# A change to a kernel

A Trainium2 kernel in raw Bass. Each change is traced through the code before it is run; then its result is given, and at the end why.

## The inputs

From the reference program:

~~~python
D_MODEL = 1024
BATCH = 1
SEQ = 256
DEPTH = 2
GRID_W = 64
MEM_LEN = 256
HEAD_DIM = 64
DA_HEADS = 4
DA_VDIM = 2 * HEAD_DIM
DA_QK = DA_HEADS * 2 * HEAD_DIM
DA_V = DA_HEADS * DA_VDIM
Q_BLOCK = 128
NA_HEADS = 8
NA_W = NA_HEADS * HEAD_DIM
NA_WIN_ROWS = 8
NA_WIN_COLS = 16
NA_QCOLS = 16
NA_KCOLS = 32
SC_W = 512
SC_K = 3
N_BRANCH = 3
BRANCH_W = 512
IN_SPLITS = (DA_QK, DA_QK, DA_V, NA_W, NA_W, NA_W, SC_W, SC_W, SC_W, N_BRANCH * D_MODEL)
IN_COLS = 7680
XA_HEADS = 4
XA_DIM = D_MODEL // XA_HEADS
D_FF = 2816
FFN_K = 3
ROPE_THETA = 10000.0
LN_EPS = 1e-5
D_MIX = D_MODEL
GLA_HEADS = 4
GLA_DK = 64
GLA_DV = 128
GLA_QK = GLA_HEADS * GLA_DK
GLA_WIDTH = GLA_HEADS * GLA_DV
GLA_LOWRANK = 16
GLA_TAU = 16.0
GLA_CHUNK = 64
SSD_HEADS = 8
SSD_HEADDIM = 64
SSD_WIDTH = SSD_HEADS * SSD_HEADDIM
SSD_GROUPS = 2
SSD_STATE = 64
SSD_BC = SSD_GROUPS * SSD_STATE
SSD_CONV = 4
SSD_CONV_DIM = SSD_WIDTH + 2 * SSD_BC
SSD_CHUNK = 128
D_FF_2 = 3584
N_EXPERTS = 8
TOP_K = 2
EPS = 1e-6
def setup_inputs(seed=0):
    out = dict(first_inputs(seed))
    for name, value in second_inputs(seed + 1).items():
        if name != "x":
            out[name + "_2"] = value
    return out
def setup_inputs(seed=0):
    import zlib
    import numpy as np
    out = dict(_drawn_inputs(seed))
    spreads = {}
    factors = {'lam_q1': 3.766,
     'lam_q2': 4.191,
     'lam_k2': 5.825,
     'subln_g': 8.0,
     'rpb': 8.0,
     'ffn_conv_b': 7.385,
     'norm1_w_2': 3.745,
     'gla_a_b_2': 5.076,
     'gla_norm_w_2': 8.0,
     'conv_b_2': 6.269,
     'ssd_norm_w_2': 26.762,
     'norm2_w_2': 3.473,
     'final_norm_w_2': 23.072,
     'd_skip_2': 30.057}
    for name, (base, spread) in spreads.items():
        noise = np.random.default_rng([zlib.crc32(name.encode()), seed]).standard_normal(out[name].shape)
        drawn = base * np.exp(spread * noise) if base else spread * noise
        out[name] = __import__('jax').numpy.asarray(drawn.astype(out[name].dtype))
    for name, factor in factors.items():
        out[name] = (out[name] * factor).astype(out[name].dtype)
    return out
~~~

## The kernel

This version passes the check below. Parts that the changes do not touch are left out, as marked.

~~~python
import math
from contextlib import ExitStack, contextmanager
import numpy as np
import concourse.bass as bass
from concourse import mybir
F32 = mybir.dt.float32
F32R = mybir.dt.float32r
ALU = mybir.AluOpType
ACT = mybir.ActivationFunctionType
AX = mybir.AxisListType
P = 128
TOK = 256
D = 1024
KD = D // P
DEPTH = 2
ALPHA = (2.0 * DEPTH) ** 0.25
SLOTS = 9
CH = 2048
CW = CH // KD
FF1, FF2 = 2816, 3584
# ... lines 21 to 23 left out
WK = CH // EC
# ... lines 25 to 30 left out
FIRST = {(kind, s): 2 * n for n, (kind, s) in enumerate(EXPERT_PARTS)}
# ... lines 32 to 38 left out
    def __init__(self, eng, own, given=()):
        self.eng, self.own, self.last = eng, own, own
        self.here, self.followed = {s.name: 1 for s in given}, set()
    def now(self, sem):
        return self.here.get(sem.name, 0)
    def bump(self, sem, by=1):
        self.followed.add(sem.name)
        self.here[sem.name] = self.here.get(sem.name, 0) + by
    def next(self, sem, by=1):
        self.bump(sem, by)
        return self.now(sem)
    def count(self, sem):
        self.last = sem if sem is not None else self.own
        self.bump(self.last)
        return self.last
# ... lines 54 to 67 left out
A_LNG, A_LNB, A_SUB, A_SCW, A_FF, A_LAM0, A_LAM1, A_LAMV = 0, 24, 48, 49, 61, 149, 150, 151
A_ALL = A_LAMV + 256
B_N1, B_N2, B_ADA, B_AB, B_GN, B_CW, B_CB, B_DTB, B_ALOG, B_DS, B_SN = 0, 8, 16, 64, 66, 67, 91, 97, 105, 113, 117
B_ALL = B_SN + 4
# ... lines 72 to 104 stand in the diff
BAD = []
def program(nc, io):
    w_in, w_branch, w_mix, xa_q, xa_kv, xa_o, ffn_in, ffn_out = (
        io[n] for n in ("w_in", "w_branch", "w_mix_out", "xa_q", "xa_kv", "xa_o", "ffn_w_in", "ffn_w_out"))
    with ExitStack() as ctx:
# ... lines 110 to 113 left out
        def sem(name):
            return ctx.enter_context(nc.semaphore(name))
        def tiles(ap, k):
            return ap.rearrange("p (k t) -> p k t", k=k)
# ... lines 118 to 122 left out
        xT = sb("xT", KD, TOK)
        work = sb("work", 2 * CH)
        yT = tiles(work[:, 0:CH], KD)
        merged = tiles(work[:, CH:2 * CH], KD)
        bias = work[:, 0:3072].rearrange("p (h j c) -> p h j c", h=8, j=6)
# ... lines 128 to 132 left out
        kb = sb("kb", 4, TOK)
        gates = sb("gates", 24, TOK)
        flat = gates[:, :, :].rearrange("p n t -> p (n t)")
# ... lines 136 to 142 left out
        par = sb("par", A_ALL)
        par2 = [par[:, l * B_ALL:(l + 1) * B_ALL] for l in range(DEPTH)]
        std = sb("std", TOK)
# ... lines 146 to 151 left out
        mods = sb("mods", DEPTH, 48)
# ... lines 153 to 197 left out
        ident = const[:, C_ID:C_ID + P]
# ... lines 199 to 201 left out
        eps1, eps2, one = (const[:, c:c + 1] for c in (C_EPS1, C_EPS2, C_ONE))
        banks = ctx.enter_context(nc.psum_tensor("bank", [P, 8, 512], F32))
        bank = [banks[:, b, :] for b in range(8)]
# ... lines 205 to 217 left out
        seg = flat[:, CH:2 * CH].rearrange("p (c h t) -> p c h t", c=2, h=8)
# ... lines 219 to 224 stand in the diff
        esilu, eact = flat[:, 0:EC], flat[:, 1024:1024 + EC]
        both = tiles(bank[6], ETILES)
        slots = const[:, C_IOTA:C_IOTA + P]
        w_loaded = [sem(f"w_loaded{s}") for s in range(6)]
        w_used = [sem(f"w_used{s}") for s in range(6)]
        bank_full = [sem(f"bank_full{b}") for b in range(8)]
        bank_free = [sem(f"bank_free{b}") for b in range(8)]
# ... lines 232 to 241 stand in the diff
        heads_ready, merged_ready, lam_dot, lam_exp = sem("heads_ready"), sem("merged_ready"), sem("lam_dot"), sem("lam_exp")
        sub_squares, sub_std, gates_ready = sem("sub_squares"), sem("sub_std"), sem("gates_ready")
# ... lines 244 to 251 left out
        down_done, x_hi_ready, x_lo_ready = sem("down_done"), sem("x_hi_ready"), sem("x_lo_ready")
# ... lines 253 to 268 left out
        chunk_hi, chunk_lo, chunk_done, src_ready, src_hi, src_lo = (
            sem(n) for n in ("chunk_hi", "chunk_lo", "chunk_done", "src_ready", "src_hi", "src_lo"))
# ... lines 271 to 317 left out
        def _(sp):
# ... lines 319 to 342 left out
            for l in range(DEPTH):
                with f.trip(LAYERS[l]):
                    parts = [(w_in[l], c) for c in range(6)]
# ... lines 346 to 352 stand in the diff
                        if (l, i) == (0, 1):
# ... lines 354 to 390 left out
        def _(pool):
# ... lines 392 to 396 left out
            pool.wait_ge(x_hi_ready, 1)
            pool.dma_start(memT[:, :, :], kpn(io["memT"])).then_inc(mem_in, 16)
            for l in range(DEPTH):
                src = io["rpb"][l].rearrange("h j i -> (h j i)")
# ... lines 401 to 407 stand in the diff
                w, c = io["ada_w_2"][n // 24], n % 24
                pool.dma_start(tiles(ring_tail[:, n % 3, :], KD), kpn(w)[:, :, c * CW:(c + 1) * CW]).then_inc(ada_loaded[n % 3], 16)
            for l in range(DEPTH):
                with f.trip(LAYERS[l]):
# ... lines 412 to 414 left out
                    pool.dma_start(par[:, :], io["par1"][l]).then_inc(par_in, 16)
                    for side in range(2):
                        for h in range(8):
                            at = io["windows"][l, :, h, 1 - side:7 - side, 63:127]
# ... lines 419 to 426 stand in the diff
            f.bump(x_ready)
            for l in range(DEPTH):
# ... lines 429 to 436 left out
        def _(pe):
# ... lines 438 to 448 left out
            def piece(t, pieces, ready):
                if t == 6:
                    pe.wait_ge(ready, f.next(ready))
                elif t % 2 == 0:
                    pe.wait_ge(pieces, f.next(pieces))
# ... lines 454 to 477 left out
            def three_normed(b, i, mixer=False):
                def before(p, t, j):
                    ready = (x_hi_ready, x_lo_ready, None)[p]
                    if ready is not None and t % 2 == 0 and j == 0:
                        pe.wait_ge(ready, pieces_of(ready))
                three(b, i, xs, order=passes(range(KD), (0,)) + passes(range(6), (2,)) + passes(range(KD), (1,)) + passes((6, 7), (2,)),
                      before=before, mixer=mixer)
# ... lines 485 to 498 left out
            def modulation(at, folds, first, full=False):
                for n in folds:
                    for j in range(2):
                        ins = nc.tensor.matmul(bank[at][:, 2 * (n - first) + j:2 * (n - first) + j + 1], fold(n)[:, j * P:(j + 1) * P], one,
                                               start=True, stop=True)
                if full:
                    ins.then_inc(mods_full, 1)
            def taken(b):
                pe.wait_ge(bank_free[b], f.now(bank_free[b]))
            def mean_piece(q, at=5):
                for t in (2 * q, 2 * q + 1):
                    mm(bank[at][:, 0:TOK], ones[:, :], yT[:, t, :], t == 0, t == KD - 1,
                       mean_ready if t == KD - 1 else None)
            def var_piece(q, at=4):
# ... lines 513 to 528 stand in the diff
                open_bank(b)
# ... lines 530 to 599 left out
            for l in range(DEPTH):
                with f.trip(LAYERS[l]):
# ... lines 602 to 661 left out
                    def late(sem, value, t0):
                        def before(p, t, j):
                            if (p, t, j) == (0, t0, 0):
                                pe.wait_ge(sem, value)
# ... lines 666 to 686 stand in the diff
                        for m in range(2):
# ... lines 688 to 701 left out
                                       probsT[:, n % 2, m, t, :], t == 0, t == 1, bank_full[b] if j and t else None)
# ... lines 703 to 708 stand in the diff
                    turn_probs(1, 4)
                    taken(3)
# ... lines 711 to 723 left out
                    for n in range(4):
                        if n == 0:
# ... lines 726 to 752 stand in the diff
                    pe.wait_ge(mods_taken, DEPTH + 2)
                three_normed(0, 0, mixer=True)
# ... lines 755 to 912 left out
                else:
                    pe.wait_ge(router_in, 16)
# ... lines 915 to 921 stand in the diff
# ... lines 922 to 1040 left out
        def _(dve):
# ... lines 1042 to 1046 left out
            def take(b, dst, src=None):
                dve.wait_ge(bank_full[b], f.next(bank_full[b]))
                v.tensor_copy(dst, pairs(b) if src is None else src).then_inc(f.count(bank_free[b]), 1)
            def norm_centre(at=5):
                dve.wait_ge(mean_ready, f.next(mean_ready))
                for q in range(4):
                    y = yT[:, 2 * q:2 * q + 2, :]
                    v.tensor_tensor(y, y, spread(bank[at][:, 0:TOK], 2), ALU.subtract).then_inc(f.count(centred), 1)
            def low_part(l, i):
                n, at = (4 if 30 <= i < 42 else 8) * CW, SLOT_OF[i % 4]
                dve.wait_ge(chunk_hi, CHUNKS * l + i + 1)
                v.tensor_tensor(ring_low[:, at, 0:n], ring(at)[:, 0:n], highs[i % 3][:, 0:n].bitcast(F32), ALU.subtract).then_inc(chunk_lo, 1)
# ... lines 1059 to 1063 left out
            def normed(src, gains, biases=None, halves=(x_hi, x_lo), covered=None):
                hi, lo = halves
                dve.wait_ge(std_ready, f.next(std_ready))
                v.reciprocal(std[:, :], std[:, :]).then_inc(f.count(inv_ready), 1)
                if covered is not None:
                    covered()
                dve.wait_ge(inv_ready, f.now(inv_ready))
                for k in range(KD):
                    v.scalar_tensor_tensor(yT[:, k, :], src[:, k, :], gains[:, k:k + 1], std[:, :],
                                           ALU.mult, ALU.mult).then_inc(f.count(scaled if k % 2 else vector_step), 1)
                for q in range(4 if biases is not None else 0):
                    dve.wait_ge(x_hi_ready, f.next(x_hi_ready))
# ... lines 1076 to 1081 stand in the diff
                v.tensor_copy(mods[:, l, at:at + width], bank[b][:, column:column + width]).then_inc(mods_taken, 1)
# ... lines 1083 to 1118 left out
            def split_low(which, i, n, order=None):
                dve.wait_ge(ffn_hi, ffn_base[which] + (i if order is None else order) + 1)
                if i == 3 * n - 1:
                    dve.wait_ge(ffn_done, ffn_base[which] + i + 2 - DEPTH_HI)
                v.tensor_tensor(ffn_low(i, n), ring(ffn_slot(i, n)), w_hi[:, i % DEPTH_HI, :].bitcast(F32), ALU.subtract).then_inc(ffn_lo, 1)
# ... lines 1124 to 1135 left out
            norm_centre()
            low_part(0, 0)
# ... lines 1138 to 1143 stand in the diff
                        dve.wait_ge(par_in, f.next(par_in, 16))
                        lv = par[:, A_LAMV:A_LAMV + 256].rearrange("p (a b d) -> p a b d", a=2, b=2)
# ... lines 1146 to 1234 left out
                    for n in range(4):
                        for br in range(3):
# ... lines 1237 to 1244 left out
                            if br:
                                dve.wait_ge(f.last, f.now(f.last))
                                m = merged[:, 2 * n:2 * n + 2, :]
                                v.tensor_tensor(m, m, dst, ALU.add).then_inc(f.count(src_ready if br == 2 else vector_step), 1)
                            if br == 0 and n:
                                mix_low(n - 1)
# ... lines 1251 to 1279 stand in the diff
                    take(2, ka[:, 0:2, :])
                    low_part(l, 55)
# ... lines 1282 to 1290 left out
                    for h in range(4):
                        b, part = 2 + h % 2, slice(2 * h, 2 * h + 2)
                        f.bump(bank_full[b])
                        dve.wait_ge(src_hi, 12 * l + 9 + h)
# ... lines 1295 to 1311 stand in the diff
                        dve.wait_ge(gate_full[p], f.next(gate_full[p]))
# ... lines 1313 to 1317 left out
                        for j in range(2):
                            v.scalar_tensor_tensor(conva[:, p, j, 1:TOK], g[:, j, 0:TOK - 1], ffp[:, 4 * j:4 * j + 1],
                                                   conva[:, p, j, 1:TOK], ALU.mult, ALU.add).then_inc(f.count(vector_step), 1)
                        dve.wait_ge(f.last, f.now(f.last))
                        for j in range(2):
# ... lines 1323 to 1329 stand in the diff
                        else:
# ... lines 1331 to 1348 stand in the diff
            def add_gated(l, which, n, b, done):
# ... lines 1350 to 1668 left out
        def _(eng):
            f = Follow(eng, scalar_step, free)
            a = nc.scalar
            def take(b, dst, src=None):
                eng.wait_ge(bank_full[b], f.next(bank_full[b]))
                a.copy(dst, tiles(bank[b][:, :], 2) if src is None else src).then_inc(f.count(bank_free[b]), 1)
# ... lines 1675 to 1681 left out
            def high_part(l, i):
                n, at = (4 if 30 <= i < 42 else 8) * CW, SLOT_OF[i % 4]
                loads[at] += 16
                eng.wait_ge(w_loaded[at], loads[at])
                if i >= 3:
                    eng.wait_ge(chunk_done, CHUNKS * l + i - 2)
                elif l:
                    eng.wait_ge(*((folded, 12 * l), (down_done, 10 * l + 1), (ffn_summed, 4 * l - 3))[i])
                a.copy(highs[i % 3][:, 0:n], ring(at)[:, 0:n]).then_inc(chunk_hi, 1)
# ... lines 1691 to 1701 left out
            def kept(biases):
                for k in range(KD):
                    ins = a.activation(xT[:, k, :], yT[:, k, :], ACT.Identity, bias=biases[:, k:k + 1])
                ins.then_inc(f.count(x_ready), 1)
            def norm(eps, src, before, each=True, at=4, covered=(None, None), more=False, same=False, between=()):
# ... lines 1707 to 1717 left out
                eng.wait_ge(var_ready, f.next(var_ready))
                a.activation(std[:, :], bank[at][:, 0:TOK], ACT.Sqrt, bias=eps).then_inc(f.count(std_ready), 1)
                if covered[1] is not None:
# ... lines 1721 to 1726 stand in the diff
                    for k in (2 * q, 2 * q + 1):
                        ins = a.activation(dst[:, k, :], yT[:, k, :], ACT.Identity, bias=biases[:, k:k + 1])
                    ins.then_inc(f.count(done if q == 3 else pieces), 1)
# ... lines 1730 to 1765 left out
            norm(eps1, yT, centred, covered=(lambda: high_part(0, 1), None))
# ... lines 1767 to 1772 stand in the diff
                    f.bump(bank_free[4])
# ... lines 1774 to 1822 left out
                    for c in range(12):
# ... lines 1824 to 1828 left out
                        if c in (2, 5, 8):
# ... lines 1830 to 1845 stand in the diff
# ... lines 1846 to 1866 left out
# ... lines 1867 to 1875 stand in the diff
                    dense(l, silu_conv, FF1 // CW, 12 * l, 12)
                    for i in range(3):
                        if l + 1 < DEPTH:
# ... lines 1879 to 1890 stand in the diff
            f.bump(x_ready, -1)
            for l in range(DEPTH):
# ... lines 1893 to 1979 left out
                else:
                    def high(e, c, done):
                        if done > 0:
# ... lines 1983 to 1989 stand in the diff
                    a.activation(pair[:, 0:2], pair[:, 0:2], ACT.Exp).then_inc(f.count(pair_exp), 1)
# ... lines 1991 to 2003 left out
                    def outputs():
                        for n in range(2):
                            a.copy(ye_hi[:, n * 512:(n + 1) * 512], bank[4 + n]).then_inc(ye_ready, 1)
# ... lines 2007 to 2045 left out
                    with eng.If(eng.value_load(crowded[0:1, 0:1], min_val=0, max_val=1) > 0):
# ... lines 2047 to 2053 stand in the diff
    for m in range(P):
# ... lines 2055 to 2113 left out
        for at, value in ((B_N1, columns(np.asarray(i["norm1_w_2"])[l])), (B_N2, columns(np.asarray(i["norm2_w_2"])[l])),
                          (B_ADA, columns(np.asarray(i["ada_b_2"])[l])), (B_AB, columns(np.asarray(i["gla_a_b_2"])[l])),
                          (B_GN, columns(np.asarray(i["gla_norm_w_2"])[l])), (B_CW, columns(np.asarray(i["conv_w_2"])[l])),
                          (B_CB, columns(np.asarray(i["conv_b_2"])[l])), (B_DTB, rows(np.asarray(i["dt_bias_2"])[l])),
                          (B_ALOG, rows(np.asarray(i["a_log_2"])[l])),
                          (B_DS, columns(np.repeat(np.asarray(i["d_skip_2"])[l], 64))),
# ... lines 2120 to 2126 left out
def kernel(**inputs):
# ... lines 2128 to 2131 left out
    io = {n: nc.dram_tensor(f"in_{n}", a.shape, F32, kind="ExternalInput").ap() for n, a in arrays.items()}
    io["out"] = nc.dram_tensor("outT", (D, TOK), F32, kind="ExternalOutput").ap()
    io["windows"] = nc.dram_tensor("windows", (DEPTH, 64, 8, 7, 127), F32, kind="Internal").ap()
# ... lines 2135 to 2137 left out
~~~

## The check

Each version is built for the chip and then run in the instruction-level simulator with its race detector on. The run must end, and the outputs must be finite and agree with the reference within bounds. A version can fail by a data race, a semaphore race, a deadlock, NaN or inf, wrong values, a read of memory that it has not written, or a refusal by the build. The simulator fills memory that was never written with NaN and refuses most reads of bytes that still belong to an earlier tile.

## Change 1, to the kernel above

~~~diff
--- before.py
+++ after.py
@@ -72,33 +72,33 @@
 LAYER1 = {
     "act_hi_ready0": 6, "act_hi_ready1": 5, "act_ready0": 6, "act_ready1": 5, "ada_loaded0": 64, "ada_loaded1": 64,
     "ada_loaded2": 64, "ada_loaded3": 32, "ada_loaded4": 48, "ada_loaded5": 32, "ada_loaded6": 48, "ada_loaded7": 48,
-    "ada_loaded8": 48, "bank_free0": 20, "bank_free1": 19, "bank_free2": 15, "bank_free3": 15, "bank_free4": 12,
-    "bank_free5": 11, "bank_free6": 14, "bank_free7": 14, "bank_full0": 20, "bank_full1": 19, "bank_full2": 15,
-    "bank_full3": 15, "bank_full4": 12, "bank_full5": 11, "bank_full6": 14, "bank_full7": 14, "bias_in": 256,
-    "centred": 12, "conv_ready0": 6, "conv_ready1": 5, "down_done": 10, "exp_ready": 20, "ffn_loaded0": 96,
+    "ada_loaded8": 48, "bank_free0": 19, "bank_free1": 18, "bank_free2": 16, "bank_free3": 16, "bank_free4": 12,
+    "bank_free5": 11, "bank_free6": 14, "bank_free7": 14, "bank_full0": 19, "bank_full1": 18, "bank_full2": 16,
+    "bank_full3": 16, "bank_full4": 12, "bank_full5": 11, "bank_full6": 14, "bank_full7": 14, "bias_in": 256,
+    "conv_ready0": 6, "conv_ready1": 5, "down_done": 10, "exp_ready": 20, "ffn_loaded0": 96,
     "ffn_loaded1": 96, "ffn_loaded2": 96, "ffn_loaded3": 80, "ffn_loaded4": 80, "ffn_loaded5": 80, "ffn_summed": 4,
     "fold_step": 0, "folded": 12, "gate_full0": 6, "gate_full1": 5, "gates_ready": 12, "heads_ready": 1,
-    "inv_ready": 3, "lam_dot": 1, "lam_exp": 1, "mean_ready": 3, "mixer_in": 2,
+    "inv_ready": 3, "lam_dot": 1, "lam_exp": 1, "mixer_in": 2,
     "mod_ready": 24, "mod_scaled": 24, "par_in": 16, "peak_ready": 20, "probs_ready": 20, "product_ready0": 6,
-    "product_ready1": 5, "scalar_step": 2, "scaled": 12, "silu_ready0": 6, "silu_ready1": 5,
-    "squares_ready": 12, "src_ready": 5, "std_ready": 3, "sub_squares": 1, "sub_std": 1, "summed": 4, "up_full0": 6,
-    "up_full1": 5, "var_ready": 3, "vector_step": 164, "w_loaded0": 240, "w_loaded1": 240, "w_loaded3": 256,
+    "product_ready1": 5, "scalar_step": 2, "silu_ready0": 6, "silu_ready1": 5,
+    "src_ready": 5, "std_ready": 3, "y_turned": 12, "x_turned": 12, "xn_first": 6, "xn_second": 6, "sub_squares": 1, "sub_std": 1, "summed": 4, "x_half": 3, "up_full0": 6,
+    "up_full1": 5, "var_ready": 3, "vector_step": 182, "w_loaded0": 240, "w_loaded1": 240, "w_loaded3": 256,
     "w_loaded4": 256, "w_used0": 21, "w_used1": 21, "w_used2": 6, "w_used3": 21, "w_used4": 21, "w_used5": 5,
-    "x_hi_ready": 12, "x_lo_ready": 12, "x_pieces": 6, "x_ready": 3,}
+    "x_hi_ready": 12, "x_lo_ready": 12, "x_ready": 3,}
 LAYER1B = {
     "act_hi_ready0": 6, "act_hi_ready1": 5, "act_ready0": 6, "act_ready1": 5, "ada_loaded0": 64, "ada_loaded1": 64,
     "ada_loaded2": 64, "ada_loaded3": 32, "ada_loaded4": 48, "ada_loaded5": 32, "ada_loaded6": 48, "ada_loaded7": 48,
-    "ada_loaded8": 48, "bank_free0": 20, "bank_free1": 19, "bank_free2": 15, "bank_free3": 15, "bank_free4": 12,
-    "bank_free5": 11, "bank_free6": 14, "bank_free7": 14, "bank_full0": 20, "bank_full1": 19, "bank_full2": 15,
-    "bank_full3": 15, "bank_full4": 12, "bank_full5": 11, "bank_full6": 14, "bank_full7": 14, "bias_in": 256,
-    "centred": 12, "conv_ready0": 6, "conv_ready1": 5, "down_done": 10, "exp_ready": 20, "ffn_loaded0": 96,
+    "ada_loaded8": 48, "bank_free0": 19, "bank_free1": 18, "bank_free2": 16, "bank_free3": 16, "bank_free4": 12,
+    "bank_free5": 11, "bank_free6": 14, "bank_free7": 14, "bank_full0": 19, "bank_full1": 18, "bank_full2": 16,
+    "bank_full3": 16, "bank_full4": 12, "bank_full5": 11, "bank_full6": 14, "bank_full7": 14, "bias_in": 256,
+    "conv_ready0": 6, "conv_ready1": 5, "down_done": 10, "exp_ready": 20, "ffn_loaded0": 96,
     "ffn_loaded1": 96, "ffn_loaded2": 96, "ffn_loaded3": 80, "ffn_loaded4": 80, "ffn_loaded5": 80, "ffn_summed": 4,
     "fold_step": 0, "folded": 12, "gate_full0": 6, "gate_full1": 5, "gates_ready": 12, "heads_ready": 1,
-    "inv_ready": 3, "lam_dot": 1, "lam_exp": 1, "mean_ready": 3, "mixer_in": 2,
+    "inv_ready": 3, "lam_dot": 1, "lam_exp": 1, "mixer_in": 2,
     "mod_ready": 24, "mod_scaled": 24, "par_in": 16, "peak_ready": 20, "probs_ready": 20, "product_ready0": 6,
-    "product_ready1": 5, "scalar_step": 2, "scaled": 12, "silu_ready0": 6, "silu_ready1": 5,
-    "squares_ready": 12, "src_ready": 5, "std_ready": 3, "sub_squares": 1, "sub_std": 1, "summed": 4, "up_full0": 6,
-    "up_full1": 5, "var_ready": 3, "vector_step": 160, "w_loaded0": 240, "w_loaded1": 240, "w_loaded3": 256,
+    "product_ready1": 5, "scalar_step": 2, "silu_ready0": 6, "silu_ready1": 5,
+    "src_ready": 5, "std_ready": 3, "y_turned": 12, "x_turned": 12, "xn_first": 6, "xn_second": 6, "sub_squares": 1, "sub_std": 1, "summed": 4, "x_half": 2, "up_full0": 6,
+    "up_full1": 5, "var_ready": 3, "vector_step": 178, "w_loaded0": 240, "w_loaded1": 240, "w_loaded3": 256,
     "w_loaded4": 256, "w_used0": 21, "w_used1": 21, "w_used2": 6, "w_used3": 21, "w_used4": 21, "w_used5": 5,
     "x_hi_ready": 8, "x_lo_ready": 8, "x_pieces": 3, "x_ready": 3,}
 LAYERS = (LAYER1, LAYER1B)
@@ -219,6 +219,13 @@
         xw = kb[:, 0:2, :].rearrange("p k t -> p (k t)")
         dtraw, dtabs, dt, aexp, wtail = (small[:, c:c + n] for c, n in ((0, 16), (16, 16), (32, 16), (48, 8), (56, 8)))
         logit, best, placef, pair = small[:, 0:16], small[:, 16:32], small[:, 32:48], small[:, 48:56]
+        stats = std[:, 0:48].rearrange("p (j q s) -> p j q s", j=2, q=4)
+        moments = std[:, 48:52].rearrange("p (j c) -> p j c", j=2)
+        dev, rinv, shift = (std[:, c:c + 2] for c in (52, 54, 56))
+        xn = tiles(flat[:, 0:CH], 2)
+        mix_banks, xa_banks, ffn_banks = (((4, 5), (6, 7)), (4, 6, 5, 7)), (((4, 5), (6, 7)), (2, 3, 4, 5)), (((0, 1), (3, 4)), (5, 6, 7, 4))
+        def feature(k, out_of):
+            return bank[out_of[k // 2]][:, (k % 2) * TOK:(k % 2 + 1) * TOK]
         htok = work[:, CH:2 * CH].rearrange("p (t d) -> p t d", t=2)
         share = small[:, 57:58]
         select, weigh = (tiles(kb[:, i, :], 2) for i in range(2))
@@ -232,10 +239,11 @@
         tensor_step, vector_step, scalar_step, pool_step = (sem(n + "_step") for n in ("tensor", "vector", "scalar", "pool"))
         inputs_in, mem_in, par_in, bias_in, par2_in = (sem(n) for n in ("inputs_in", "mem_in", "par_in", "bias_in", "par2_in"))
         windows_out, const_in = sem("windows_out"), sem("const_in")
-        x_ready, y_ready, mean_ready, centred = sem("x_ready"), sem("y_ready"), sem("mean_ready"), sem("centred")
-        x_pieces, y_pieces = sem("x_pieces"), sem("y_pieces")
+        x_ready, mean_ready, centred = sem("x_ready"), sem("mean_ready"), sem("centred")
+        x_pieces = sem("x_pieces")
         squares_ready, var_ready, std_ready = sem("squares_ready"), sem("var_ready"), sem("std_ready")
         summed, added, inv_ready, scaled = (sem(n) for n in ("summed", "added", "inv_ready", "scaled"))
+        y_turned, x_turned, xn_first, xn_second, x_half = (sem(n) for n in ("y_turned", "x_turned", "xn_first", "xn_second", "x_half"))
         answer_ready = sem("answer_ready")
         mixer_in, peak_ready, exp_ready, probs_ready = (
             sem("mixer_in"), sem("peak_ready"), sem("exp_ready"), sem("probs_ready"))
@@ -346,7 +354,8 @@
                     for k in range(24):
                         parts.append((w_in[l], 6 + k if k < 12 else 18 + gate_rows(k) // 2))
                     parts += [(w_branch[l, b], n) for n in range(4) for b in (2, 0, 1)]
-                    parts += [(w_mix[l], n) for n in range(4)] + [(xa_kv[l], n) for n in range(4)] + [(xa_q[l], n) for n in range(4)]
+                    parts += [(w_mix[l], n) for n in range(4)]
+                    parts += [(w, n) for first in (0, 2) for w in (xa_kv[l], xa_q[l]) for n in (first, first + 1)]
                     parts += [(xa_kv[l], n) for n in range(4, 8)] + [(xa_o[l], n) for n in range(4)]
                     for i, (w, c) in enumerate(parts):
                         load(kpn(w)[:, :, c * CW:(c + 1) * CW], SLOT_OF[i % 4])
@@ -401,7 +410,6 @@
                 pool.dma_start(io["windows"][l].rearrange("c h j i -> c (h j i)"),
                                bass.AP(src.tensor, src.offset, [[0, 64], [1, 8 * 7 * 127]])).then_inc(windows_out, 16)
             pool.wait_ge(windows_out, 16 * DEPTH)
-            f.bump(mean_ready)
             def fetch(n, first):
                 if n >= first + 3:
                     pool.wait_ge(folded, n - 2)
@@ -419,8 +427,8 @@
                             src = bass.AP(at.tensor, at.offset, [[8 * 7 * 127 - 1, 64], [127, 6], [1, 64]])
                             pool.wait_ge(chunk_done, CHUNKS * l + 3 + (8 * side + h) * 10 // 16)
                             pool.dma_start(bias[64 * side:64 * side + 64, h], src).then_inc(bias_in, 16)
-                    pool.wait_ge(mean_ready, f.now(mean_ready) + 2)
-                    f.bump(mean_ready, 3)
+                    pool.wait_ge(y_turned, f.now(y_turned) + 8)
+                    f.bump(y_turned, 12)
                     for n in range(12 * l, 12 * l + 12):
                         fetch(n, 12 * l)
             pool.wait_ge(x_ready, f.now(x_ready) + 1)
@@ -513,16 +521,34 @@
                 pe.wait_ge(squares_ready, f.next(squares_ready))
                 for t in (2 * q, 2 * q + 1):
                     mm(bank[at][:, 0:TOK], ones[:, :], squares[:, t, :], t == 0, t == KD - 1, var_ready if t == KD - 1 else None)
+            def flipped(out, src, done=None):
+                ins = nc.tensor.transpose(out, src, ident)
+                if done is not None:
+                    ins.then_inc(f.count(done), 1)
+                elif spent:
+                    ins.then_inc(f.count(w_used[spent.pop()]), 1)
+            def piece_turned(q, into):
+                for j in range(2):
+                    for t in range(2):
+                        at = (q % 2) * TOK + t * P
+                        flipped(bank[into[j][q // 2]][:, at:at + P], yT[:, 2 * q + t, j * P:(j + 1) * P], y_turned if j and t else None)
+            def turned_back(out_of):
+                for h in range(2):
+                    pe.wait_ge(xn_first, f.next(xn_first))
+                    pe.wait_ge(xn_second, f.next(xn_second))
+                    for k in range(4 * h, 4 * h + 4):
+                        for j in range(2):
+                            flipped(feature(k, out_of)[:, j * P:(j + 1) * P], xn[:, j, k * P:(k + 1) * P], x_turned if k % 2 and j else None)
             def idle_products(n, b=7):
                 for _ in range(n):
                     nc.tensor.matmul(bank[b][:, :], zeros[:, 0:P], zeros[:, :], start=True, stop=True)
-            def norm_var(at=4, idle=(5, 8), rest=None):
-                idle_products(idle[0])
+            def norm_var(at=4, idle=(5, 8), rest=None, b=7):
+                idle_products(idle[0], b)
                 for q in range(4):
                     var_piece(q, at)
                 if rest is not None:
                     rest()
-                idle_products(idle[1])
+                idle_products(idle[1], b)
             def turn_probs(u, n):
                 pe.wait_ge(probs_ready, f.next(probs_ready))
                 b = 4 + u % 2
@@ -666,21 +692,26 @@
                         return before
                     pe.wait_ge(src_lo, 8 * l + 6)
                     three(0, 42, xs, order=passes(range(6)) + passes((6, 7)), before=late(src_lo, 8 * l + 7, 6))
+                    for b in range(4, 8):
+                        taken(b)
                     for n in range(1, 4):
                         three(n, 42 + n, xs)
+                        taken(n - 1)
+                        piece_turned(n - 1, mix_banks[0])
                     mem = (mem_hi, mem_lo)
+                    def last_piece(p, t, j):
+                        if (p, t, j) == (0, 4, 0):
+                            taken(3)
+                            piece_turned(3, mix_banks[0])
+                    def back_within(p, t, j):
+                        if (p, t, j) == (0, 4, 0):
+                            turned_back(mix_banks[1])
                     pe.wait_ge(src_lo, 8 * l + 8)
-                    three(0, 46, mem)
-                    taken(3)
-                    for q in range(4):
-                        mean_piece(q)
-                    three(1, 47, mem)
-                    for q in range(4):
-                        var_piece(q)
-                    three(2, 48, mem)
-                    three(3, 49, mem)
-                    three_normed(0, 50)
-                    three(1, 51, xs)
+                    three(2, 46, mem, before=last_piece)
+                    three(3, 47, mem, before=back_within)
+                    three_normed(0, 48)
+                    three(1, 49, xs)
+                    three(2, 50, mem)
                     def memory_scores(u):
                         b = u % 2
                         open_bank(b)
@@ -703,6 +734,7 @@
                     taken(1)
                     memory_scores(0)
                     memory_scores(1)
+                    three(3, 51, mem)
                     three(2, 52, xs)
                     turn_probs(0, 4)
                     three(3, 53, xs)
@@ -726,27 +758,36 @@
                             three(0, 58, xs, order=passes(range(4)) + passes(range(4, 8)), before=late(bank_free[3], values_in, 4))
                         else:
                             three(n, 58 + n, xs)
+                        if n == 1:
+                            for b in range(4, 8):
+                                taken(b)
                         if n:
                             taken(n - 1)
-                            mean_piece(n - 1)
+                            piece_turned(n - 1, xa_banks[0])
                     taken(3)
-                    mean_piece(3)
-                    norm_var()
+                    piece_turned(3, xa_banks[0])
+                    idle_products(7, 1)
+                    turned_back(xa_banks[1])
+                    idle_products(2, 1)
                     folds = range(12 * l, 12 * l + 12)
                     def first_columns():
                         pe.wait_ge(folded, 12 * (l + 1))
                         modulation(2, folds[0:5], 12 * l)
                     ffn(l, FF1 // CW, first_columns)
+                    f.bump(var_ready, 3)
                     modulation(2, folds[5:8], 12 * l)
                     for q in range(4):
                         pe.wait_ge(summed, f.next(summed))
-                        mean_piece(q, 3)
-                    modulation(2, folds[8:10], 12 * l)
-                    norm_var(idle=(0, 8), rest=lambda: modulation(2, folds[10:12], 12 * l, True))
+                        piece_turned(q, ffn_banks[0])
+                    modulation(2, folds[8:12], 12 * l, True)
+                    idle_products(3)
+                    turned_back(ffn_banks[1])
+                    if l + 1 < DEPTH:
+                        idle_products(2, 1)
             for l in range(DEPTH):
                 if l == 0:
                     pe.wait_ge(mods_taken, DEPTH)
-                    norm_var()
+                    norm_var(b=1)
                 else:
                     modulation(3, range(29, 33), 24)
                     norm_var(0, (0, 8), lambda: modulation(3, range(33, 36), 24, True))
@@ -915,7 +956,7 @@
                     w = router_w
                     open_bank(0)
                     for t in range(KD):
-                        piece(t, y_pieces, y_ready)
+                        piece(t, x_pieces, x_pieces)
                         for j in range(2):
                             mm(bank[0][:, 8 * j:8 * j + 8], yT[:, t, j * P:(j + 1) * P], w[:, t, :], (t, j) == (0, 0), t == KD - 1,
                                bank_full[0] if (j, t) == (1, KD - 1) else None, skip_group_check=True)
@@ -1076,6 +1117,38 @@
                     for k in (2 * q, 2 * q + 1):
                         v.scalar_tensor_tensor(lo[:, k, :], yT[:, k, :], biases[:, k:k + 1], hi[:, k, :].bitcast(F32),
                                                ALU.add, ALU.subtract).then_inc(f.count(x_lo_ready if k % 2 else vector_step), 1)
+            def piece_moments(q, into):
+                dve.wait_ge(y_turned, f.next(y_turned))
+                for j in range(2):
+                    src = bank[into[j][q // 2]][:, (q % 2) * TOK:(q % 2 + 1) * TOK]
+                    v.bn_stats(stats[:, j, q, :], src).then_inc(f.count(vector_step), 1)
+            def inverted():
+                dve.wait_ge(f.last, f.now(f.last))
+                for j in range(2):
+                    v.bn_aggr(moments[:, j, :], std[:, 24 * j:24 * j + 24]).then_inc(f.count(var_ready if j else vector_step), 1)
+                dve.wait_ge(std_ready, f.next(std_ready))
+                v.reciprocal(rinv, dev).then_inc(f.count(vector_step), 1)
+                dve.wait_ge(f.last, f.now(f.last))
+                v.scalar_tensor_tensor(shift, moments[:, :, 0], -1.0, rinv, ALU.mult, ALU.mult).then_inc(f.count(inv_ready), 1)
+            def first_normalised(into):
+                dve.wait_ge(inv_ready, f.now(inv_ready))
+                for h in range(2):
+                    v.tensor_scalar(xn[:, 0, 512 * h:512 * h + 512], bank[into[0][h]][:, :], rinv[:, 0:1], shift[:, 0:1],
+                                    ALU.mult, ALU.add).then_inc(f.count(xn_first), 1)
+            def lows(gains, biases, out_of, halves):
+                hi, lo = halves
+                for q in range(4):
+                    dve.wait_ge(x_hi_ready, f.next(x_hi_ready))
+                    if q < 2:
+                        for k in (2 * q, 2 * q + 1):
+                            v.tensor_scalar(xT[:, k, :], feature(k, out_of), gains[:, k:k + 1], biases[:, k:k + 1],
+                                            ALU.mult, ALU.add).then_inc(f.count(vector_step), 1)
+                        dve.wait_ge(f.last, f.now(f.last))
+                    else:
+                        kept_in = (x_half, x_ready)[q - 2]
+                        dve.wait_ge(kept_in, f.next(kept_in))
+                    part = slice(2 * q, 2 * q + 2)
+                    v.tensor_tensor(lo[:, part, :], xT[:, part, :], hi[:, part, :].bitcast(F32), ALU.subtract).then_inc(f.count(x_lo_ready), 1)
             def mods_take(n, l, at, width, b):
                 column = at if l else 0
                 dve.wait_ge(mods_full, n)
@@ -1138,6 +1211,7 @@
             normed(yT, eln[:, 0:8], eln[:, 8:16], xs)
             low_part(0, 1)
             low_part(0, 2)
+            f.bump(x_ready)
             for l in range(DEPTH):
                 with f.trip(LAYERS[l]):
                     def mix_lambda():
@@ -1251,29 +1325,36 @@
                             if c == 11:
                                 mix_low(3)
                             low_part(l, 33 + c)
-                    dve.wait_ge(x_ready, 3 * l + 1)
+                    if l == 0:
+                        dve.wait_ge(x_ready, 1)
                     for n in range(4):
+                        if n:
+                            piece_moments(n - 1, mix_banks[0])
                         dve.wait_ge(bank_full[n], f.next(bank_full[n]))
                         residual(n, n, bank_free[n])
-                        low_part(l, 45 + n)
+                        if n < 3:
+                            low_part(l, 45 + n)
                         if n == 0:
                             dve.wait_ge(src_hi, 12 * l + 8)
                             v.tensor_tensor(mem_lo[:, :, :], memT[:, :, :], mem_hi[:, :, :].bitcast(F32), ALU.subtract).then_inc(src_lo, 1)
-                    take(0, qb[:, 0:2, :])
-                    norm_centre()
+                    piece_moments(3, mix_banks[0])
+                    inverted()
+                    first_normalised(mix_banks[0])
+                    low_part(l, 48)
+                    take(2, qb[:, 0:2, :])
+                    lows(par[:, A_LNG:A_LNG + 8], par[:, A_LNB:A_LNB + 8], mix_banks[1], xs)
                     low_part(l, 49)
-                    take(1, qb[:, 2:4, :])
-                    normed(yT, par[:, A_LNG:A_LNG + 8], par[:, A_LNB:A_LNB + 8], xs, lambda: low_part(l, 50))
+                    take(3, qb[:, 2:4, :])
+                    low_part(l, 50)
+                    take(0, qa[:, 0:2, :])
                     low_part(l, 51)
-                    for n in (2, 3):
-                        take(n, kb[:, 2 * (n % 2):2 * (n % 2) + 2, :])
+                    take(1, qa[:, 2:4, :])
                     low_part(l, 52)
-                    for n in range(2):
-                        take(n, qa[:, 2 * n:2 * n + 2, :])
-                        if n == 0:
-                            low_part(l, 53)
+                    take(2, kb[:, 0:2, :])
                     peaks(0, 1.0 / 16)
                     peaks(1, 1.0 / 16)
+                    low_part(l, 53)
+                    take(3, kb[:, 2:4, :])
                     normalise(0, False)
                     normalise(1, False)
                     low_part(l, 54)
@@ -1295,17 +1376,20 @@
                         v.tensor_tensor(xs[1][:, part, :], pairs(b), xs[0][:, part, :].bitcast(F32), ALU.subtract).then_inc(f.count(bank_free[b]), 1)
                         if h == 1:
                             low_part(l, 60)
-                    dve.wait_ge(x_ready, 3 * l + 2)
                     for n in range(4):
+                        if n:
+                            piece_moments(n - 1, xa_banks[0])
                         dve.wait_ge(bank_full[n], f.next(bank_full[n]))
                         residual(n, n, bank_free[n])
                         if n == 0:
                             low_part(l, 61)
                         if n == 2:
                             split_low(l, 0, FF1 // CW)
-                    norm_centre()
-                    split_low(l, 1, FF1 // CW)
-                    normed(yT, par[:, A_LNG + 8:A_LNG + 16], par[:, A_LNB + 8:A_LNB + 16])
+                            split_low(l, 1, FF1 // CW)
+                    piece_moments(3, xa_banks[0])
+                    inverted()
+                    first_normalised(xa_banks[0])
+                    lows(par[:, A_LNG + 8:A_LNG + 16], par[:, A_LNB + 8:A_LNB + 16], xa_banks[1], (x_hi, x_lo))
                     def form(p, i):
                         v.tensor_copy(ffp[:, :], par[:, bass.ds(i * 8 + A_FF, 8)]).then_inc(f.count(vector_step), 1)
                         dve.wait_ge(f.last, f.now(f.last))
@@ -1323,7 +1407,6 @@
                             v.scalar_tensor_tensor(conva[:, p, j, 0:TOK - 1], g[:, j, 1:TOK], ffp[:, 4 * j + 2:4 * j + 3],
                                                    conva[:, p, j, 0:TOK - 1], ALU.mult, ALU.add).then_inc(f.count(conv_ready[p] if j else vector_step), 1)
                     dense(l, form, FF1 // CW, 12 * l, 12)
-                    dve.wait_ge(x_ready, f.now(x_ready) + 3)
                     for i in range(2):
                         if l + 1 < DEPTH:
                             low_part(l + 1, i)
@@ -1331,18 +1414,19 @@
                             mixer_low(0, i)
                     for n in range(4):
                         dve.wait_ge(ffn_summed, f.next(ffn_summed))
+                        if n:
+                            piece_moments(n - 1, ffn_banks[0])
                         residual(n, 4 + n, summed)
+                    piece_moments(3, ffn_banks[0])
+                    inverted()
+                    first_normalised(ffn_banks[0])
+                    mods_take(l + 1, 0, 24 * l, 24, 2)
                     if l + 1 < DEPTH:
+                        lows(par[:, A_LNG + 16:A_LNG + 24], par[:, A_LNB + 16:A_LNB + 24], ffn_banks[1], xs)
                         low_part(l + 1, 2)
                     else:
+                        f.bump(x_ready)
                         mixer_low(0, 2)
-                    norm_centre(3)
-                    def behind_inverse():
-                        mods_take(l + 1, 0, 24 * l, 24, 2)
-                    if l + 1 < DEPTH:
-                        normed(yT, par[:, A_LNG + 16:A_LNG + 24], par[:, A_LNB + 16:A_LNB + 24], xs, behind_inverse)
-                    else:
-                        normed(yT, par[:, A_LNG + 16:A_LNG + 24], covered=behind_inverse)
             def rms_gain(l, which, done=None):
                 v.scalar_tensor_tensor(gain[:, :], mods[:, l, 24 * which + 8:24 * which + 16], 1.0,
                                        par2[l][:, 8 * which:8 * which + 8], ALU.add, ALU.mult).then_inc(f.count(done), 1)
@@ -1721,6 +1805,21 @@
                     covered[1]()
                 if not more:
                     a.preload_act_table(ACT.Silu if eps is eps2 else ACT.Exp)
+            def second_normalised(eps, into):
+                a.preload_act_table(ACT.Sqrt)
+                eng.wait_ge(var_ready, f.next(var_ready))
+                a.activation(dev, moments[:, :, 1], ACT.Sqrt, bias=eps).then_inc(f.count(std_ready), 1)
+                eng.wait_ge(inv_ready, f.next(inv_ready))
+                for h in range(2):
+                    a.activation(xn[:, 1, 512 * h:512 * h + 512], bank[into[1][h]][:, :], ACT.Identity, bias=shift[:, 1:2],
+                                 scale=rinv[:, 1:2]).then_inc(f.count(xn_second), 1)
+            def outputs(dst, gains, biases, out_of, pieces, done, qs=range(4), fresh=True):
+                for q in qs:
+                    if fresh:
+                        eng.wait_ge(x_turned, f.next(x_turned))
+                    for k in (2 * q, 2 * q + 1):
+                        ins = a.activation(dst[:, k, :], feature(k, out_of), ACT.Identity, bias=biases[:, k:k + 1], scale=gains[:, k:k + 1])
+                    ins.then_inc(f.count(done if q == 3 else pieces), 1)
             def biased(dst, biases, pieces, done):
                 for q in range(4):
                     eng.wait_ge(scaled, f.next(scaled))
@@ -1767,6 +1866,7 @@
             biased(xs[0], eln[:, 8:16], x_hi_ready, x_hi_ready)
             high_part(0, 2)
             kept(eln[:, 8:16])
+            f.bump(inv_ready)
             for l in range(DEPTH):
                 with f.trip(LAYERS[l]):
                     f.bump(bank_full[4])
@@ -1830,16 +1930,18 @@
                             mix_high(c // 3)
                     eng.wait_ge(mem_in, 16)
                     a.copy(mem_hi[:, :, :], memT[:, :, :]).then_inc(src_hi, 1)
-                    for i in range(45, 50):
+                    for i in range(45, 49):
                         high_part(l, i)
-                    norm(eps1, yT, centred, covered=(None, lambda: high_part(l, 50)))
-                    biased(xs[0], par[:, A_LNB:A_LNB + 8], x_hi_ready, x_hi_ready)
-                    high_part(l, 51)
-                    kept(par[:, A_LNB:A_LNB + 8])
-                    for i in (52, 53, 54):
+                    second_normalised(eps1, mix_banks[0])
+                    affine = par[:, A_LNG:A_LNG + 8], par[:, A_LNB:A_LNB + 8], mix_banks[1]
+                    outputs(xs[0], *affine, x_hi_ready, x_hi_ready)
+                    outputs(xT, *affine, x_half, x_ready, (2, 3), False)
+                    a.preload_act_table(ACT.Exp)
+                    for i in range(49, 54):
                         high_part(l, i)
                     exps(0)
                     exps(1)
+                    high_part(l, 54)
                     high_part(l, 55)
                     probs_out(0, 0, True)
                     high_part(l, 56)
@@ -1867,9 +1969,11 @@
                     high_part(l, 61)
                     split_high(l, 0, FF1 // CW)
                     split_high(l, 1, FF1 // CW)
-                    norm(eps1, yT, centred)
-                    biased(x_hi, par[:, A_LNB + 8:A_LNB + 16], x_hi_ready, x_hi_ready)
-                    kept(par[:, A_LNB + 8:A_LNB + 16])
+                    second_normalised(eps1, xa_banks[0])
+                    affine = par[:, A_LNG + 8:A_LNG + 16], par[:, A_LNB + 8:A_LNB + 16], xa_banks[1]
+                    outputs(x_hi, *affine, x_hi_ready, x_hi_ready)
+                    outputs(xT, *affine, x_half, x_ready, (2, 3), False)
+                    a.preload_act_table(ACT.Exp)
                     def silu_conv(p):
                         eng.wait_ge(conv_ready[p], f.next(conv_ready[p]))
                         a.activation(silu[:, p, :, :], conva[:, p, :, :], ACT.Silu).then_inc(f.count(silu_ready[p]), 1)
@@ -1879,12 +1983,14 @@
                             high_part(l + 1, i)
                         else:
                             mixer_high(0, i)
-                    norm(eps1, yT, centred, more=l + 1 == DEPTH)
+                    second_normalised(eps1, ffn_banks[0])
+                    affine = par[:, A_LNG + 16:A_LNG + 24], par[:, A_LNB + 16:A_LNB + 24], ffn_banks[1]
                     if l + 1 < DEPTH:
-                        biased(xs[0], par[:, A_LNB + 16:A_LNB + 24], x_hi_ready, x_hi_ready)
-                        kept(par[:, A_LNB + 16:A_LNB + 24])
+                        outputs(xs[0], *affine, x_hi_ready, x_hi_ready)
+                        outputs(xT, *affine, x_half, x_ready, (2, 3), False)
+                        a.preload_act_table(ACT.Exp)
                     else:
-                        biased(xT, par[:, A_LNB + 16:A_LNB + 24], x_pieces, x_ready)
+                        outputs(xT, *affine, x_pieces, x_ready)
             def silu_gate(p):
                 eng.wait_ge(gate_full[p], f.next(gate_full[p]))
                 a.activation(silu[:, p, :, :], tiles(bank[2 * p][:, :], 2), ACT.Silu).then_inc(f.count(silu_ready[p]), 1)
@@ -1983,7 +2089,7 @@
                             eng.wait_ge(part_done, done)
                         eng.wait_ge(ffn_loaded[c % 6], f.next(ffn_loaded[c % 6], 16))
                         a.copy(ew_hi[:, (e * len(PARTS) + c) % DEPTH_HI, :], ring(c % 6)).then_inc(f.count(part_hi), 1)
-                    biased(yT, mods[:, l, 24:32], y_pieces, y_ready)
+                    biased(yT, mods[:, l, 24:32], x_pieces, x_pieces)
                     high(0, 0, 0)
                     high(0, 1, 0)
                     eng.wait_ge(route_in, f.next(route_in))
@@ -2047,7 +2153,7 @@
                         experts(0)
                         last_norm(1)
     if BAD:
-        raise AssertionError("counts per trip differ from the tables")
+        raise AssertionError("counts per trip differ from the tables" + str([{k: (per.get(k), v) for k, v in w.items()} for per, w in BAD]))
 def constants():
     c = np.zeros((P, C_ALL), np.float32)
     c[:, C_ID:C_ID + P] = np.eye(P)
~~~

### Trace

1. Hunks in order.
   - Tables: the per-layer counts change.
   - Views: `stats`, `moments`, `dev`, `rinv`, `shift` lie in `std` columns 0..57; `xn` is `flat[:, 0:2048]`; there are three bank tables and `feature`.
   - Semaphores: `y_turned`, `x_turned`, `xn_first`, `xn_second`, `x_half` arrive; `y_ready` and `y_pieces` go.
   - Sync: `xa_kv` and `xa_q` loads are interleaved.
   - Pool: waits on `y_turned` replace `mean_ready`.
   - PE: `flipped`, `piece_turned`, `turned_back`; the `xa`, `ffn` and norm sections are reordered; the router uses `x_pieces`.
   - DVE: `piece_moments`, `inverted`, `first_normalised`, `lows`; takes and low parts move; three `x_ready` waits go or narrow.
   - ACT: `second_normalised`, `outputs`; `high_part` calls move.
   - The assertion text grows.

2. Do the tables match? For `vector_step`, the three removed `normed` calls gave 4 each from the scale loop, plus 4 for each call with biases: 24 in layer 0, 20 in layer 1, leaving 140 in both. Added are 3×8 for `bn_stats`, 3×2 in `inverted`, and 4 per `lows` call (3 calls, then 2): 140+24+6+12=182 and 140+24+6+8=178. Both match. Bank 0 changes from two takes to one, bank 2 from one to two: 19 and 16 match. `y_turned` 12, `x_turned` 12, `xn_first` 6, `var_ready` 3, `x_half` 3/2 and `x_lo_ready` 12/8 follow from the loops.

3. Do the local counts agree? ACT has `f.bump(inv_ready)` for the opening `normed`. DVE has `f.bump(x_ready)` before the layers and another in the last layer's `else`, giving 3 per layer. PE has `f.bump(var_ready, 3)`, since DVE now makes those increments. Pool adds 12 to `y_turned`. The body of `trip` is left out.

4. Do transposes cover the right bytes? For `mix_banks`, piece q=0, j=0 goes to bank 4 columns 0..255, q=1 to 256..511, q=2 and 3 to bank 5; j=1 uses 6 and 7. `xn[:, j, 512h:...]` then holds features 512h onward. `turned_back` sends k=0,1 to bank 4, 2,3 to 6, 4,5 to 5, 6,7 to 7. Layout and ident transpose agree.

5. Does PE overwrite a bank still being normalised? Half h=0 waits for the first `xn_first` and `xn_second`, the readers of banks 4 and 6, and writes exactly 4 and 6. Half 1 does the same for 5 and 7. For `xa`, banks 2 and 3 were released by `taken(2)` and `taken(3)`; 4 and 5 are rewritten only after both `xn_first` counts. For ffn, 5 and 6 were read before `summed` reached 4; 7 likewise, and bank 4 follows ACT's second `xn_second`. All are ordered.

6. Does `piece_moments(0)` read bank 4 while piece 1 is written to it? DVE runs `piece_moments(n - 1, ...)` and then `residual(n, n, bank_free[n])`. PE runs `taken(1)` before `piece_turned(1, ...)`. The residual's increment lies behind the two `bn_stats` in a FIFO queue, as the Trainium skill's PSUM page states for VectorE, and piece 1 waits for it. In ffn, `summed` plays the same part. No collision.

7. Can ACT and DVE read one bank together? ACT's `outputs(xs[0])` finishes q=0 in bank 4, raises `x_hi_ready`, and moves to bank 6. DVE then reads bank 4. The second ACT call takes only q=2,3 (banks 5, 7), DVE only q=0,1 (4, 6). In xa the sets are {4,5} against {2,3}, in ffn {7,4} against {5,6}. They stay disjoint.

8. Are same-engine reads covered? `inverted` waits on `f.last` for the statistics. `shift` reads `moments` after `std_ready`, which ACT raises only after `var_ready` on the second `bn_aggr`. `rinv` is waited for, as is `shift` through `inv_ready`. `lows` waits before reading its own `xT` writes and takes `x_half` and `x_ready` for ACT's. That last wait replaces the removed `x_ready` waits before the later residuals. Twenty-four inputs are four groups of six, and a 256-wide `bn_stats` reads one bank.

9. Deadlock in the mix part? DVE's low 47 at n=2 needs high 47, which needs chunk 44 done: `three(2, 44, xs)`, already possible. `piece_moments(3)` needs `last_piece` inside chunk 46; its `taken(3)` needs `residual(3)`, earlier on DVE. ACT runs high 48 (chunk 45 done), then the square root. `turned_back` inside chunk 47 needs `xn` from both, neither needing chunk 47. DVE then does low 48, takes bank 2 and runs `lows`; PE's chunk 48 follows. The chain moves.

10. The xa start: chunks 46, 47 are kv 0,1 into `qb`; 48, 49 are q 0,1 into `qa`; 50, 51 go to `kb`. `memory_scores(0)` and `(1)` use the first two heads, whose takes come earlier on DVE. High 53 needs chunk 50, available; high 54 follows `exps` and needs chunk 51, which waits only for bank 3 and low 51. `turn_probs(0, 4)` opens bank 4, which still held features: its `probs_ready` comes after DVE's `lows`, and the exps behind it follow ACT's outputs. Ordered.

11. At xa's end `split_low(l, 1)` now stands before `residual(3)`. PE's chunk 61 and `piece_turned(2)` need only `residual(2)`, earlier on DVE, so the ring slot drains and no cycle appears.

12. `idle_products(7, 1)` in xa writes bank 1 after `taken(1)`; the ffn calls use 7 after `summed`=4, then 1 after both `xn_first`. At the second part's start `b=1` avoids bank 7, but `var_piece` writes bank 4, which ACT reads at q=3. The norm is in the ACT function after `outputs`; if its squares run on ACT, FIFO order closes this. Those lines are left out.

13. `xn` overlays `gates`: DVE's merge reads came earlier and ACT writes its half after `inv_ready`. Other overlays of `flat`, such as the fold buffer, are left out. The Pool's `y_turned`+8 comes after chunk 61, where the second `mean_ready` stood.

14. Router: `piece(t, x_pieces, x_pieces)` makes four waits against four increments of `biased`. The table now gives layer 0 no `x_pieces` and layer 1 three, as `outputs` makes. No other `x_pieces` increments are printed. The later local `def outputs()` rebinds the name only after the first part's last use.

15. No printed line shows a fault. The riskiest new access is PE writing the second half of a bank whose first half `bn_stats` reads; `taken(n - 1)` before `piece_turned` closes it, with `residual` placed after `piece_moments`. Remaining risk lies in unseen overlays and in bank 4 at the handover. The forecast is a pass.

Verdict before the run: it passes the check (chance of passing: 75 in 100).

### Result

The version passed the check. It also gave the right result on a Trainium2 chip.

## Why change 1 passed

A near version failed with a data race:

~~~text
PsumBankConflict: PSUM bank conflict (core 0): Activation READ(bank) and the earlier PE WRITE(bank) both use PSUM bank 7, partitions 0-31, and nothing orders them: the earlier instruction is PE instruction #9164 and engine Activation is only synchronized with PE instructions through #9155.
Prior Instruction I-11996 :  PE Matmult out=[dt.float32@bank_set+3584:[[4096, 128], [1, 512]]] in=[dt.bfloat16@zeros_set:[[512, 128], [1, 512]], dt.bfloat16@zeros_set:[[512, 128], [1, 128]]] start_tensor_calc=True stop_tensor_calc=True tile_size=(128, 128) tile_position=(0, 0) 
[cut]
~~~

From that version to this one:

~~~diff
--- before.py
+++ after.py
@@ -543,11 +543,11 @@
                 for _ in range(n):
                     nc.tensor.matmul(bank[b][:, :], zeros[:, 0:P], zeros[:, :], start=True, stop=True)
-            def norm_var(at=4, idle=(5, 8), rest=None):
-                idle_products(idle[0])
+            def norm_var(at=4, idle=(5, 8), rest=None, b=7):
+                idle_products(idle[0], b)
                 for q in range(4):
                     var_piece(q, at)
                 if rest is not None:
                     rest()
-                idle_products(idle[1])
+                idle_products(idle[1], b)
             def turn_probs(u, n):
                 pe.wait_ge(probs_ready, f.next(probs_ready))
@@ -788,5 +788,5 @@
                 if l == 0:
                     pe.wait_ge(mods_taken, DEPTH)
-                    norm_var()
+                    norm_var(b=1)
                 else:
                     modulation(3, range(29, 33), 24)
~~~

The place most easily broken is the handover from the first part to the second. `ffn_banks[1]` is `(5, 6, 7, 4)`, so in the last layer `outputs(xT, *affine, x_pieces, x_ready)` makes ACT read bank 7 at q=2 and bank 4 at q=3. PE passes `pe.wait_ge(mods_taken, DEPTH)` and starts `norm_var`. DVE issues that `mods_take` after `first_normalised`; it does not wait for ACT's outputs. Only `idle_products(idle[0], b)` stands before the first `squares_ready` wait.

The near version's idle products went to bank 7. Its message names a PE write from `zeros` into bank 7 and an unordered Activation read. The q=2 output read is likely the partner: after its `x_turned` transpose PE issues four more transposes and five idle products, nine in all, which fits #9155 to #9164.

`norm_var(b=1)` moves them to bank 1. In that tail bank 1 is only in `ffn_banks[0]`, read by DVE's `bn_stats` and `first_normalised`, and `turned_back` waited for both `xn_first` counts. Before the change the outputs came from `yT` in SBUF, so bank 7 had no such reader.

The deciding rule is the Trainium skill's PSUM page: two engines must not touch one bank and quadrant at once. The checker enforces it as an ordering demand.

The trace in hindsight. The forecast was right. Step 12 decided it: it noted that `b=1` avoids bank 7 and that the ffn's idle products go to bank 1 only after both `xn_first`. It did not name the reader of bank 7, ACT's q=2 output, and step 15 ranked a different access as the riskiest. Steps 3, 12 and 13 rested on left-out lines: the body of `trip`, where the squares run, and the overlays of `flat`. The pass settles, for the simulator, the doubt about bank 4 at the handover and about those overlays; the right result on the chip shows that run only.

To carry over. When a change moves an engine's reads into a PSUM bank, check every warm-up matmul that writes that bank, and whether the wait before it covers the last reader rather than another engine's progress.
